# A change to a kernel

A Trainium2 kernel in raw Bass. Each change is traced through the code before it is run; then its result is given, and at the end why.

## The inputs

From the reference program:

~~~python
D_MODEL = 1024
BATCH = 1
SEQ = 512
DEPTH = 1
HEAD_DIM = 64
NSA_HEADS = 8
NSA_KV_HEADS = 2
SWA_HEADS = 8
SWA_KV_HEADS = 2
N_HEADS = NSA_HEADS + SWA_HEADS
MIX_WIDTH = N_HEADS * HEAD_DIM
CMP_LEN = 32
CMP_STRIDE = 16
CMP_HIDDEN = 128
SEL_LEN = 64
N_SEL = 16
NSA_WINDOW = 512
NSA_Q_BLOCK = 64
SWA_WINDOW = 128
SWA_Q_BLOCK = 128
D_FF = 2816
CONV_W = 3
PLE_DIM = 256
RMS_EPS = 1e-6
NEG_INF = -1e30
FORCE_BONUS = 1e6
NSA_Q_W = NSA_HEADS * HEAD_DIM
NSA_KV_W = NSA_KV_HEADS * HEAD_DIM
NSA_GATE_W = 3 * NSA_HEADS
SWA_Q_W = SWA_HEADS * HEAD_DIM
SWA_KV_W = SWA_KV_HEADS * HEAD_DIM
IN_SPLITS = [NSA_Q_W] + [NSA_KV_W] * 6 + [NSA_GATE_W, SWA_Q_W, SWA_KV_W, SWA_KV_W]
IN_WIDTH = sum(IN_SPLITS)
IN_SPLIT_POINTS = [int(v) for v in np.cumsum(IN_SPLITS)[:-1]]
DEPTH_2 = 2
CTX_LEN = 256
GRID_W = 64
N_MIXERS = 2
N_LAYERS_A = (DEPTH_2 + 1) // 2
N_LAYERS_B = DEPTH_2 // 2
BRANCH_WIDTH = D_MODEL
DA_HEAD_DIM = 64
DA_HEADS = BRANCH_WIDTH // (2 * DA_HEAD_DIM)
def setup_inputs(seed=0):
    out = dict(first_inputs(seed))
    for name, value in second_inputs(seed + 1).items():
        if name != "x":
            out[name + "_2"] = value
    return out
def setup_inputs(seed=0):
    import zlib
    import numpy as np
    out = dict(_drawn_inputs(seed))
    spreads = {}
    factors = {'cmp_pe_k': 8.0,
     'cmp_pe_v': 5.615,
     'attn_post_g': 3.562,
     'mlp_pre_g': 3.393,
     'conv_b': 8.0,
     'mlp_post_g': 5.152,
     'ada_b_2': 4.837,
     'pre_g_2': 3.731,
     'post_g_2': 4.706,
     'a_lambda_2': 3.996,
     'a_subln_g_2': 6.148,
     'b_qk_g_2': 8.0}
    for name, (base, spread) in spreads.items():
        noise = np.random.default_rng([zlib.crc32(name.encode()), seed]).standard_normal(out[name].shape)
        drawn = base * np.exp(spread * noise) if base else spread * noise
        out[name] = __import__('jax').numpy.asarray(drawn.astype(out[name].dtype))
    for name, factor in factors.items():
        out[name] = (out[name] * factor).astype(out[name].dtype)
    return out
~~~

## The kernel

This version passes the check below. Parts that the changes do not touch are left out, as marked.

~~~python
import math
import numpy as np
import concourse.bass as bass
from concourse import mybir
F32 = mybir.dt.float32
F32R = mybir.dt.float32r
I32 = mybir.dt.int32
ALU = mybir.AluOpType
ACT = mybir.ActivationFunctionType
AX = mybir.AxisListType
P = 128
S = 512
C = 256
D = 1024
KD = D // P
TX, TC = S // P, C // P
TA = TX + TC
T6 = TA * P
HD = 64
GD = 128
GROUPS, PER_G = 2, 4
NCMP, CMP_W = 31, 32
# ... lines 23 to 47 left out
    def up(self, event=None, by=1):
        self.n += by
        if event is not None:
            self.seen[event] = self.n
        return self.h, by
    def at(self, event):
        if self.known is None:
            return self.h, 1
        return self.h, self.known[self.name][event]
# ... lines 57 to 80 left out
class Memory:
    def __init__(self, nc, offset):
        self.nc, self.offset = nc, offset
    def tile(self, name, shape, dtype=F32):
        t = self.nc.alloc_sbuf_tensor_at(name, shape, dtype, offset=self.offset)
        self.offset += -(-4 * math.prod(shape[1:]) // 32) * 32
        return t
class Kernel:
    def __init__(self, nc, ins, outs, known):
        self.nc, self.ins, self.outs = nc, ins, outs
        self.sig = {n: Signal(nc, n, known) for n in SIGNALS}
# ... lines 92 to 103 left out
    def lay_memory(self):
        nc = self.nc
        self.ps = nc.alloc_psum_tensor("ps", [P, 8, 512], F32)
        m = Memory(nc, -(-nc.sbuf_base // 32) * 32)
        self.w_raw = m.tile("w_raw", [P, 2, 2, 512])
        self.w_hi, self.w_lo = m.tile("w_hi", [P, 2, KD, 512], F32R), m.tile("w_lo", [P, 2, KD, 512], F32R)
# ... lines 110 to 116 left out
        base = m.offset
# ... lines 118 to 121 left out
        after_h = m.offset
# ... lines 123 to 126 left out
        self.rows1 = Memory(nc, after_h).tile("rows1", [P, TX, D])
        self.y2 = Memory(nc, after_h + 4 * TX * D).tile("y2", [P, 2, D])
# ... lines 129 to 134 left out
        late = Memory(nc, at_k)
        self.x2, self.post1 = late.tile("x2", [P, TX, D]), late.tile("post1", [P, D])
# ... lines 137 to 158 left out
        late = Memory(nc, after_k)
        self.first_ff = late.tile("w_first_hi", [P, KD, 512], F32R), late.tile("w_first_lo", [P, KD, 512], F32R)
# ... lines 161 to 166 left out
        m = Memory(nc, after_h)
        self.h6 = m.tile("h6_hi", [P, KD, T6], F32R), m.tile("h6_lo", [P, KD, T6], F32R)
        after_h6 = m.offset
        self.prow, self.pcol = m.tile("p_rows", [P, TX, PE_IN]), m.tile("p_cols", [P, KP, S])
        self.wple, self.th = m.tile("w_ple", [P, KP, D]), m.tile("gate_tanh", [P, 2, 512])
# ... lines 172 to 178 stand in the diff
        assert m.offset <= after_h
        m = Memory(nc, base)
# ... lines 181 to 192 stand in the diff
        self.cosa, self.sina, self.lamt = m.tile("cos_a", [P, TX, HD // 2]), m.tile("sin_a", [P, TX, HD]), m.tile("lam", [P, 8])
# ... lines 194 to 200 stand in the diff
        self.gq, self.gk = tables.tile("gq", [P, GD]), tables.tile("gk", [P, GD])
        self.at8 = m.tile("p8_turned", [P, TA, 256])
        self.qcos, self.qsin = m.tile("q_cos", [P, TX, GD]), m.tile("q_sin", [P, TX, GD])
        self.v8 = m.tile("v8", [P, TA, 256])
        self.k8 = m.tile("k8_hi", [P, 2, T6], F32R), m.tile("k8_lo", [P, 2, T6], F32R)
        self.q8 = m.tile("q8_hi", [P, 2, 2, S], F32R), m.tile("q8_lo", [P, 2, 2, S], F32R)
# ... lines 207 to 214 left out
    def list_weights(self):
        ins, w = self.ins, []
# ... lines 217 to 238 left out
        for i in range(2):
            w.append((("q8", i), [(0, 512, b_in[:, i * 512:(i + 1) * 512])], 0, KD))
            c = D + 512 + i * 512
            w.append((("z8", i), [(0, 512, b_in[:, c:c + 512])], 0, KD))
# ... lines 243 to 254 stand in the diff
        return self.acc1[:, j, :, :] if (layer, j) < (0, EARLY_MOD) else self.acc
    def xin(self):
        return self.ins["x"].rearrange("(t p) d -> p t d", p=P)
    def ctx_in(self):
        return self.ins["ctx_2"].rearrange("(t p) d -> p t d", p=P)
    def row(self, v):
        return v.rearrange("(a n) -> a n", a=1).partition_broadcast(P)
# ... lines 262 to 266 left out
def sp_program(k, sp):
    s = k.sig
    for t in range(TX):
        sp.dma_start(k.rows1[:, t, :], k.xin()[:, t, :]).then_inc(*s[f"x_in{t}"].up("x", 16))
    pair = 0
    for tile, pieces, row0, chunks in k.weights:
        for q in range(0, chunks, 2):
# ... lines 274 to 276 left out
            for c0, n, src in pieces:
                rows = src[row0 + q * P:row0 + (q + 2) * P, :].rearrange("(c p) n -> p c n", p=P)
                sp.dma_start(k.w_raw[:, r, :, c0:c0 + n], rows).then_inc(*s[f"w_loaded{r}"].up(pair, 16))
            pair += 1
    sp.wait_ge(*s["prod"].at(("z8", 7)))
    sp.wait_ge(*s["gate_out"].at(2))
    sp.wait_ge(*s["x_out"].at(("7", TX - 1)))
    sp.dma_start(k.post9[:, :], k.row(k.gate_dram[2, :])).then_inc(*s["post9_in"].up("all", 16))
# ... lines 285 to 287 left out
def product_behind(tile):
    what = tile[0]
    if what == "kv":
        return ("kv", 0, 3) if tile[1] == 0 else ("v", TX - 1)
    if what in ("q", "ff"):
        return (*tile, 3)
    if what in ("o", "gate", "out1"):
        return (what, TX - 1, tile[1])
    if what == "out0":
        return (what, TA - 1, tile[1])
    if what == "down":
        return (*tile, TX - 1)
    if what == "head":
        return ("z", tile[1], 1)
    if what == "q8":
        return ("row8", 2 * tile[1] + 1, TX - 1)
    return ("kv8", TX + 1) if what == "kv8" else ("z8", 4 * tile[1] + 3)
# ... lines 305 to 314 left out
def pool_program(k, pool):
    s = k.sig
    pool.memset(k.ones[:, :], 1.0).then_inc(*s["ones_set"].up("ones"))
    for t in range(TX):
        if t % 2 == 0:
            pool.wait_ge(*s["rms"].at(("x1", t + 1)))
        pool.tensor_scalar(k.rows1[:, t, :], k.rows1[:, t, :], k.stat[:, 1, t:t + 1], None, ALU.mult).then_inc(*s["scaled"].up(("x1", t)))
    pair = 0
    for i, (tile, pieces, row0, chunks) in enumerate(k.weights):
        if i == 2:
# ... lines 325 to 342 stand in the diff
            if q == 0:
                s["w_split"].seen[tile] = s["w_split"].n
            pair += 1
# ... lines 346 to 352 left out
def pe_cols(k, pe, cols, tile, chunks, bank, c0, event, n=S):
# ... lines 354 to 357 left out
    m.then_inc(*k.sig["prod"].up(event))
def pe_rows(k, pe, cols, tile, chunks, t, bank, c0, n, event, out0=0, start=True, stop=True, k0=0):
    for c in range(chunks):
        if c % 2 == 0:
            pe.wait_ge(*split_at(k, tile, c))
        a = [x[:, k0 + c, t * P:(t + 1) * P] for x in cols]
        m = three(pe, k.ps[:, bank, out0:out0 + n], a, k.hl(tile, c, c0, n), start and c == 0, stop and c == chunks - 1)
    m.then_inc(*k.sig["prod"].up(event))
def pe_turn(k, pe, row, bank, g, event):
    for j in range(4):
        c = (4 * g + j) * P
        m = pe.transpose(k.ps[:, bank, j * P:(j + 1) * P], row[:, c:c + P], k.ident[:, :])
    m.then_inc(*k.sig["turn_ps"].up(event))
# ... lines 371 to 374 left out
class Quad:
# ... lines 376 to 386 left out
    def place(self, e):
        return self.slots[e // self.per_bank], (e % self.per_bank) * self.w
# ... lines 389 to 403 left out
HEAD_TILES = (0, 1, TX, TX + 1, 2, 3)
# ... lines 405 to 408 left out
def beside_units(hd):
    rows = [("row", hd + 1, t) for t in range(TA)] if hd < 7 else []
    return rows[0:TX] + [("z", hd, j) for j in range(2)] + rows[TX:]
def bank_order():
    units = [("row", 0, 3)]
# ... lines 414 to 430 left out
def beside8(n):
    pair, i = n // 8, n % 8
# ... lines 433 to 436 left out
    return ("out1", 0, i // 2 - 2), range(3 * (i % 2), 3 * (i % 2) + 3)
def done_beside8(n):
    if n == 0 or n > 28:
        return None
# ... lines 441 to 457 stand in the diff
OUT1_BANK = (5, 0, 2, 5)
def pe_program(k, pe):
    pe_block_one_attention(k, pe)
# ... lines 461 to 468 left out
def pe_block_one_attention(k, pe):
    s = k.sig
    pe.wait_ge(*s["consts"].at("all"))
    for t in range(TX):
        pe.wait_ge(*s["scaled"].at(("x1", t)))
        for g in range(2):
            if t >= 2:
                pe.wait_ge(*s["turn_lo"].at(("h1", t - 2, g)))
            pe_turn(k, pe, k.rows1[:, t, :], 4 + 2 * (t % 2) + g, g, ("h1", t, g))
    pe.wait_ge(*s["turn_lo"].at(("h1", TX - 1, 1)))
    for c in range(KD):
        if c % 2 == 0:
            pe.wait_ge(*split_at(k, ("kv", 0), c))
        for j in range(4):
            m = three(pe, k.ps[:, j, :], k.hl(("kv", 0), c, j * P, P), [x[:, c, :] for x in k.h1], c == 0, c == KD - 1)
            if c == KD - 1:
                m.then_inc(*s["prod"].up(("kv", 0, j)))
# ... lines 486 to 494 left out
    m.then_inc(*s["prod"].up("gcol"))
# ... lines 496 to 559 left out
    for e, c0 in q.heads(slot):
# ... lines 561 to 564 left out
def pe_quad_turn(k, pe, qs, q, i):
# ... lines 566 to 573 left out
    for e in range(PER_G):
# ... lines 575 to 577 left out
        else:
            slot, c0 = q.place(e)
# ... lines 580 to 603 left out
    for slot in slots_behind(qs, -1):
# ... lines 605 to 615 left out
def pe_mod_sum(k, pe, layer, j, bank, c0=0):
# ... lines 617 to 635 left out
def pe_project_out(k, pe):
    s = k.sig
    def turn_out(t):
        pe.wait_ge(*s["scaled"].at(("out1", t)))
        if t == 0:
            pe.wait_ge(*s["o_lo"].at(6 * TX - 1))
        for g in range(2):
            if t > 0:
                pe.wait_ge(*s["turn_lo"].at(("h2", t - 1, g)))
            pe_turn(k, pe, k.rows1[:, t, :], 6 + g, g, ("h2", t, g))
# ... lines 646 to 705 left out
def pe_gate(k, pe):
# ... lines 707 to 724 left out
    def turn_out(t):
        row = k.y4[:, t, :] if t < TX else k.ctx5[:, t - TX, :]
        pe.wait_ge(*s["scaled"].at(("h6", t)))
        for g in range(2):
            if not outs:
                pe.wait_ge(*(s["end_copied"].at(2) if g == 0 else s["pcol"].at(1)))
            else:
                pe.wait_ge(*s["turn_tmp"].at(("h6", outs[-1], g)))
            pe_turn(k, pe, row, 6 + g, g, ("h6", t, g))
        outs.append(t)
# ... lines 735 to 784 left out
    for unit in beside_units(hd):
        kind, h, t = unit
        bank, i = head_bank(k, unit), k.bank_order.index(unit)
# ... lines 788 to 830 left out
def pe_head_at(k, pe, hd, i, j):
# ... lines 832 to 838 left out
    for a, c in enumerate(head_turns(i)[j]):
        c0 = c * P if HEAD_TILES[i] < TX else (c - TX) * P
# ... lines 841 to 853 left out
def pe_heads(k, pe):
    s = k.sig
    for t in range(TA):
        if t == 3:
            pe.wait_ge(*s["turn_lo"].at(("h6", TX - 1, 1)))
# ... lines 859 to 863 left out
    for hd in range(8):
# ... lines 865 to 873 left out
        for n in range(12):
# ... lines 875 to 877 left out
            late = tile_behind(hd, n)
# ... lines 879 to 888 left out
        for _ in beside:
# ... lines 890 to 894 left out
def pe_out0(k, pe):
    s = k.sig
    def turn_out(t):
        pe.wait_ge(*s["scaled"].at(("out3", t)))
# ... lines 899 to 905 stand in the diff
            pe.wait_ge(*s["added"].at(("y3", t - 2)))
        for nh in range(2):
# ... lines 908 to 919 stand in the diff
    if before is not None:
        pe.wait_ge(*s["qk_lo"].at(before))
    for e in range(2):
        for a in range(2):
            m = pe.transpose(k.ps[:, 7, (2 * e + a) * P:(2 * e + a + 1) * P], x[:, e, a, :], k.ident[:, :])
    m.then_inc(*s["turned8"].up(event))
# ... lines 926 to 929 left out
def pe_product8(k, pe, unit, chunks):
    s, bank = k.sig, bank8(unit)
    for c in chunks:
# ... lines 933 to 936 left out
        if unit[0] == "row8":
            _, pair, t = unit
            tile, c0 = ("q8", pair // 2), pair % 2 * 256
            out, a = k.ps[:, bank, 0:256], [x[:, c, t * P:(t + 1) * P] for x in k.h6]
            b = k.hl(tile, c, c0, 256)
        elif unit[0] == "z8":
            tile, c0 = ("z8", unit[1] // 4), unit[1] % 4 * P
            out, a, b = k.ps[:, bank, :], k.hl(tile, c, c0, P), [x[:, c, 0:S] for x in k.h6]
        else:
            _, t, nh = unit
            tile = ("out1", nh)
            if c == 0:
                pe.wait_ge(*s["y_lo"].at(("g", 5)))
# ... lines 950 to 953 left out
        if c == KD - 1:
            m.then_inc(*s["prod"].up(unit))
def pe_scores8(k, pe, n):
# ... lines 957 to 963 stand in the diff
        pe.wait_ge(*s["exped"].at(n - 1))
    for i, (x, kk) in enumerate(((0, 0), (0, 1), (1, 0))):
        for b in range(2):
            m = pe.matmul(k.ps[:, b, 0:384], k.q8[x][:, pair % 2, e, t * P:(t + 1) * P], k.k8[kk][:, pair // 2, b * 384:(b + 1) * 384],
# ... lines 968 to 978 left out
def pe_values8(k, pe, i):
# ... lines 980 to 983 left out
    for c in range(TA):
        m = pe.matmul(k.ps[:, 2 + h % 2, i % 2 * 256:i % 2 * 256 + 256], k.v8[:, c, h // 4 * GD:(h // 4 + 1) * GD], k.at8[:, c, :],
                      start=c == 0, stop=c == TA - 1)
    m.then_inc(*s["valued"].up(i))
def pe_grouped(k, pe):
# ... lines 989 to 999 stand in the diff
    pe_turn8(k, pe, (0, 1), k.rot8, ("kv8", TX + 1))
    whole(("row8", 0, 3))
    pe_turn8(k, pe, (0, 3), k.rot8, (0, 1))
# ... lines 1003 to 1008 left out
        unit, chunks = beside8(n)
# ... lines 1010 to 1016 left out
def pe_out1(k, pe):
    s = k.sig
    def part(t, nh, chunks):
        for c in chunks:
            if c % 2 == 0:
                pe.wait_ge(*split_at(k, ("out1", nh), c))
            m = three(pe, k.ps[:, OUT1_BANK[t] + nh, :], [x[:, c, t * P:(t + 1) * P] for x in k.g8], k.hl(("out1", nh), c, 0, 512), c == 0, c == KD - 1)
            if c == KD - 1:
                m.then_inc(*s["prod"].up(("out1", t, nh)))
    pe_unit_turn8(k, pe, 31, 0)
    pe.wait_ge(*s["y_lo"].at(("g", 6)))
# ... lines 1028 to 1035 left out
    pe.wait_ge(*s["y_lo"].at(("g", 7)))
# ... lines 1037 to 1039 left out
    for t in range(2, TX):
        if t == 3:
            pe.wait_ge(*s["added"].at(("y4", 0)))
        for nh in range(2):
            part(t, nh, range(KD))
def act_turn(k, act, hi, bank, event, gain=None):
    s = k.sig
    act.wait_ge(*s["turn_ps"].at(event))
    if gain is None:
        act.activation(hi, k.chunks(bank), ACT.Copy, scale=1.0).then_inc(*s["turn_hi"].up(event))
# ... lines 1050 to 1053 left out
def act_turn_shifted(k, act, hi, tmp, bank, event, before, gain, shift):
    s = k.sig
    act.wait_ge(*s["turn_ps"].at(event))
    if before is not None:
        act.wait_ge(*s["turn_lo"].at(before))
# ... lines 1059 to 1064 left out
def act_squares(k, act, x, junk, i, event):
    act.activation(junk[:, :], x, ACT.Square, accum_out=k.halves[:, 0, i:i + 1]).then_inc(*k.sig["sq"].up(event))
def act_scale(k, act, out, x, i, event):
    act.activation(out, x, ACT.Copy, scale=k.stat[:, 1, i:i + 1]).then_inc(*k.sig["scaled"].up(event))
# ... lines 1069 to 1079 left out
    s, ins = k.sig, k.ins
# ... lines 1081 to 1115 left out
    for _ in early[0]:
# ... lines 1117 to 1128 left out
    for _ in range(2):
# ... lines 1130 to 1136 left out
    for _ in early[1]:
# ... lines 1138 to 1184 left out
        before = quad_of(qs, slot - SLOTS_P)
        act.wait_ge(*s["b_turned"].at((before.n, len(before.chunks) - 1)))
    for e, c0 in q.heads(slot):
# ... lines 1188 to 1193 left out
def act_quad_copy(k, act, qs, q, i):
    s, n = k.sig, turn_number(qs, q.n, i)
    rows = CMP_W if q.chunks[i][0] == "cmp" else P
# ... lines 1197 to 1199 left out
    act.copy(k.pt1[0:rows, n % 3, :], k.ps[0:rows, 4 + n % 2, :]).then_inc(*s["b_pt"].up(n))
# ... lines 1201 to 1212 left out
    for slot in slots_behind(qs, -1):
# ... lines 1214 to 1246 left out
def act_project_out(k, act):
    s = k.sig
    last = quads()[-1]
    act.wait_ge(*s["b_scored"].at(last.slots[-1]))
# ... lines 1251 to 1287 stand in the diff
    act.wait_ge(*s["x_out"].at(("1", TX - 1)))
    act.dma_start(k.conv[:, 0:3, :], k.ins["conv_w"]).then_inc(*s["conv_in"].up("all", 16))
    act.dma_start(k.conv[:, 3, :], k.ins["conv_b"]).then_inc(*s["conv_in"].up("all", 16))
    act.wait_ge(*s["conv_in"].at("all"))
    mod = None
    for j in range(N_FT):
        if j % 2 == 0 and j < N_FT - 1:
            mod = act_mod_loads(k, act, *GATE_UP_MOD[j // 2], 2)
        for e in range(2):
            f = 2 * j + e
            a_ps, u_ps, ce = k.ps[:, ff_bank(j, 2 * e), :], k.ps[:, ff_bank(j, 2 * e + 1), :], k.c[:, e, :]
            act.wait_ge(*s["prod"].at(("ff", j, 2 * e)))
# ... lines 1300 to 1303 left out
            act.activation(a_ps, ce, ACT.Square, scale=GELU_A).then_inc(*s["ff_sq"].up((j, e)))
# ... lines 1305 to 1318 left out
def act_down(k, act):
    s = k.sig
    act_mod_end(k, act, 0)
    act.wait_ge(*s["prod"].at(("ff", N_FT - 1, 3)))
    act.dma_start(k.post4[:, :], k.row(k.ins["mlp_post_g"])).then_inc(*s["post4_in"].up("all", 16))
# ... lines 1324 to 1326 left out
    for nh in range(2):
# ... lines 1328 to 1333 left out
        for t in range(TX):
            act.wait_ge(*s["prod"].at(("down", nh, 3, t)))
            half = k.y4[:, t, nh * 512:(nh + 1) * 512]
            act.activation(half, k.ps[:, t, :], ACT.Square, accum_out=k.squares_y[:, t, nh:nh + 1]).then_inc(*s["act_step"].up())
# ... lines 1338 to 1340 left out
def act_gate(k, act):
# ... lines 1342 to 1349 left out
    def turn_out(t):
        gain, shift = k.modulated(0, t)
        for g in range(2):
            ks = slice(4 * g, 4 * g + 4)
            act_turn_shifted(k, act, k.h6[0][:, ks, t * P:(t + 1) * P], k.tmp5[:, g, :], 6 + g, ("h6", t, g),
                             ("h6", outs[-1], g) if outs else None, gain[:, ks], shift[:, ks])
        outs.append(t)
# ... lines 1357 to 1399 left out
    bank = head_bank(k, ("row", hd, t))
# ... lines 1401 to 1416 left out
    for unit in beside_units(hd):
        kind, h, t = unit
        bank = head_bank(k, unit)
# ... lines 1420 to 1447 left out
def act_head_exp(k, act, hd, n):
# ... lines 1449 to 1462 left out
    act.activation(folded(k.p6[:, i % 2 if sub == 0 else 2, 0:w], bs), bank_view(k, bs, P, cols), ACT.Exp, bias=f[:, sub:sub + 1], scale=-1.0,
                   accum_out=f[:, 2 + sub:3 + sub]).then_inc(*s["head_exped"].up((hd, n)))
# ... lines 1465 to 1468 left out
    pair = i // 2
# ... lines 1470 to 1473 left out
def act_heads(k, act):
# ... lines 1475 to 1479 left out
    act.dma_start(k.p6[:, 0, 0:4 * HD], k.row(k.ins["a_lambda_2"])).then_inc(*s["tabs_in"].up("all", 16))
# ... lines 1481 to 1487 left out
    for hd in range(8):
# ... lines 1489 to 1492 left out
        for n in range(12):
            late = tile_behind(hd, n)
# ... lines 1495 to 1511 left out
            if hd == 7 and n >= 5:
                act.wait_ge(*s["prod"].at(("z", 7, 1)))
                if n == 11:
                    act.wait_ge(*s["head_y"].at(6))
                act.activation(k.h6[0][:, n - 5, :], k.y6[:, n - 5, :], ACT.Copy, scale=1.0).then_inc(*s["y_hi"].up(n - 5))
        for _ in beside:
# ... lines 1518 to 1523 left out
    act.activation(k.h6[0][:, 7, :], k.z6[:, :], ACT.Copy, scale=1.0).then_inc(*s["y_hi"].up(7))
def act_out0(k, act):
    s = k.sig
    act.wait_ge(*s["head_valued"].at((7, 2)))
    act.wait_ge(*s["x_out"].at(("4", TX - 1)))
    act.wait_ge(*s["gate_out"].at(2))
    act.dma_start(k.post7[:, 0, :], k.row(k.gate_dram[0, :])).then_inc(*s["post7_in"].up("all", 16))
    act.dma_start(k.post7[:, 1, :], k.row(k.gate_dram[1, :])).then_inc(*s["post7_in"].up("all", 16))
    for t in range(TX):
        act.dma_start(k.x7[:, t, :], k.x_dram[:, t, :]).then_inc(*s[f"x7_in{t}"].up("x", 16))
    act.dma_start(k.x7[:, TX:TA, :], k.ctx_in()).then_inc(*s["x7_in4"].up("x", 16))
    def turn_out(t):
        gain, shift = k.modulated(1, t)
        for g in range(2):
# ... lines 1538 to 1565 stand in the diff
    act.activation(hi.rearrange("p a (e n) -> p a e n", e=2), k.ps[:, 7, :].rearrange("p (e a n) -> p a e n", e=2, a=2), ACT.Copy,
                   scale=1.0).then_inc(*s["qk_hi"].up(event))
def act_read8(k, act, unit):
    s, bank = k.sig, bank8(unit)
    act.wait_ge(*s["prod"].at(unit))
    if unit[0] == "row8":
# ... lines 1572 to 1578 stand in the diff
    s, pair, e, t, f = k.sig, n // 8, n // 4 % 2, n % 4, k.st8[:, n % 4, :]
    act.wait_ge(*s["least"].at(n))
    if n >= 2:
        act.wait_ge(*s["turned"].at((n - 2, 1)))
    act.activation(folded(k.p8[:, n % 2, :], [0, 1]), bank_view(k, [0, 1], P, 384), ACT.Exp, bias=f[:, 1:2],
                   scale=k.ss8[:, pair % 2, 1, 2 * t + e:2 * t + e + 1], accum_out=f[:, 2:3]).then_inc(*s["exped"].up(n))
# ... lines 1585 to 1591 left out
             k.ps[:, 4, 0:P * len(c)].rearrange("p (c n) -> p c n", n=P)).then_inc(*s["pt"].up((n, j)))
def act_y8(k, act, h):
    s = k.sig
    act.wait_ge(*s["gated"].at(h))
# ... lines 1596 to 1616 stand in the diff
    query_turned(0, 1)
    act_read8(k, act, ("row8", 0, 3))
    query_turned(0, 3)
    for n in range(32):
# ... lines 1621 to 1625 left out
        unit = done_beside8(n)
# ... lines 1627 to 1632 left out
def act_out1(k, act):
# ... lines 1634 to 1638 left out
    for t in range(TX):
        act_add(k, act, "y4", t, k.x9, k.y9[:, t % 2, :], OUT1_BANK[t], None, ("out1", t, 1), None)
        act.wait_ge(*s["added"].at(("y4", t)))
        act.dma_start(out[:, t, :], k.x9[:, t, :]).then_inc(*s["out_out"].up(t, 16))
def dve_rsqrt_steps(k, dve, out, ssq, count, event):
# ... lines 1644 to 1646 left out
    if s["rms"].n > 0:
        dve.wait_ge(*s["rms"].now())
# ... lines 1649 to 1656 left out
    for i in range(3):
# ... lines 1658 to 1667 left out
        else:
            m.then_inc(*s["rms"].up(event))
        yield
def dve_rsqrt(k, dve, out, ssq, count, event):
    for _ in dve_rsqrt_steps(k, dve, out, ssq, count, event):
# ... lines 1673 to 1675 left out
def dve_turn(k, dve, hi, lo, bank, event, gain=None):
# ... lines 1677 to 1679 left out
        dve.tensor_tensor(lo, k.chunks(bank), hi, ALU.subtract).then_inc(*s["turn_lo"].up(event))
# ... lines 1681 to 1687 left out
    dve.tensor_tensor(lo, tmp.rearrange("p (k n) -> p k n", k=4), hi, ALU.subtract).then_inc(*s["turn_lo"].up(event))
# ... lines 1689 to 1714 left out
    for _ in dve_mod_steps(k, dve, 0, 0, 3):
# ... lines 1716 to 1741 left out
    for _ in dve_mod_steps(k, dve, 0, 1, 3):
# ... lines 1743 to 1808 left out
    for e, c0 in q.heads(slot):
# ... lines 1810 to 1816 left out
def dve_quad_scale(k, dve, qs, q):
# ... lines 1818 to 1828 left out
    for e in range(PER_G):
        slot, c0 = q.place(e)
# ... lines 1831 to 1840 left out
    for slot in slots_behind(qs, -1):
# ... lines 1842 to 1849 left out
        for slot in slots_behind(qs, q.n):
# ... lines 1851 to 1880 left out
def dve_mod_sum(k, dve, layer, j, bank, c0=0):
# ... lines 1882 to 1902 left out
    for name, event in loads:
# ... lines 1904 to 1909 left out
    dve.tensor_tensor(x[:, t, :], x[:, t, :], yt, ALU.add).then_inc(*s["added"].up((tag, t)))
def dve_last(k, dve, tag, t):
    dve.wait_ge(*k.sig["sq"].at((tag, "x", t)))
    dve_inverse_rms(k, dve, 2 * t + 3, 2 * t + 4, (tag, "x", t))
def dve_project_out(k, dve):
    s = k.sig
    def turn_out(t):
        for g in range(2):
            ks = slice(4 * g, 4 * g + 4)
            dve_turn(k, dve, *(x[:, ks, t * P:(t + 1) * P] for x in k.h1), 6 + g, ("h2", t, g), gain=k.gx[:, 1, ks])
# ... lines 1920 to 1957 left out
        for _ in dve_mod_steps(k, dve, *b, 3):
# ... lines 1959 to 1964 left out
def dve_gate(k, dve):
# ... lines 1966 to 1977 left out
    def turn_out(t):
        for g in range(2):
            ks = slice(4 * g, 4 * g + 4)
            dve_turn_shifted(k, dve, *(x[:, ks, t * P:(t + 1) * P] for x in k.h6), k.tmp5[:, g, :], ("h6", t, g))
# ... lines 1982 to 2012 left out
def dve_rope(k, dve, out, t1, t2, x, cos, sin, half):
    s = k.sig
    n = x.shape[1]
    shape = [P, n, half]
    a = sin.rearrange("p (o n) -> p o n", o=1)
    if s["dve_step"].n > 0:
        dve.wait_ge(*s["dve_step"].now())
    dve.tensor_tensor(t1.rearrange("p v (a n) -> p v a n", a=2), x.rearrange("p v (a n) -> p v a n", a=2),
                      cos.rearrange("p (o u n) -> p o u n", o=1, u=1).to_broadcast([P, n, 2, half]), ALU.mult)
    dve.tensor_tensor(t2[:, :, 0:half], x[:, :, half:2 * half], a[:, :, 0:half].to_broadcast(shape), ALU.mult)
    dve.tensor_tensor(t2[:, :, half:2 * half], x[:, :, 0:half], a[:, :, half:2 * half].to_broadcast(shape), ALU.mult).then_inc(*s["dve_step"].up())
    dve.wait_ge(*s["dve_step"].now())
    if len(out.shape) == 3:
        return dve.tensor_tensor(out, t1, t2, ALU.add)
    dve.tensor_tensor(out[:, :, 1, :], t1, t2, ALU.add).then_inc(*s["dve_step"].up())
    dve.wait_ge(*s["dve_step"].now())
    return dve.tensor_tensor(out[:, :, 0, :], t1, t2, ALU.add)
# ... lines 2030 to 2046 left out
    for unit in beside_units(hd):
        kind, h, t = unit
        bank = head_bank(k, unit)
# ... lines 2050 to 2091 left out
def dve_heads(k, dve):
# ... lines 2093 to 2108 left out
    for hd in range(8):
# ... lines 2110 to 2113 left out
        for n in range(12):
# ... lines 2115 to 2125 left out
            if hd == 7 and n >= 5:
                dve.wait_ge(*s["y_hi"].at(n - 5))
                dve.tensor_tensor(k.h6[1][:, n - 5, :], k.y6[:, n - 5, :], k.h6[0][:, n - 5, :], ALU.subtract).then_inc(*s["y_lo"].up(n - 5))
        for _ in beside:
# ... lines 2130 to 2134 left out
    dve.tensor_tensor(k.h6[1][:, 7, :], k.z6[:, :], k.h6[0][:, 7, :], ALU.subtract).then_inc(*s["y_lo"].up(7))
def dve_out0(k, dve):
    s = k.sig
    def turn_out(t):
        for g in range(2):
            ks = slice(4 * g, 4 * g + 4)
            dve_turn_shifted(k, dve, *(x[:, ks, t * P:(t + 1) * P] for x in k.h6), k.tmp7[:, g, :], ("h8", t, g))
    for t in range(TA):
        if t >= 2:
# ... lines 2144 to 2151 stand in the diff
    rstd = k.ssk[:, 1, 4 * i:4 * i + 4]
    dve.wait_ge(*s["raw_sq"].at(("kv8", 2 * i + 1)))
    dve_rsqrt(k, dve, rstd, k.ssk[:, 0, 4 * i:4 * i + 4], GD, ("kv8", i))
    dve.wait_ge(*s["rms"].at(("kv8", i)))
    dve.wait_ge(*s["raw_in"].at(2 * i + 1))
    for e in range(2):
        t, x = 2 * i + e, k.raw8[:, i, e, :, :]
        for a in range(2):
            m = dve.scalar_tensor_tensor(x[:, a, :], x[:, a, :], rstd[:, 2 * e + a:2 * e + a + 1], k.gk[:, :], ALU.mult, ALU.mult)
        if t < TX:
# ... lines 2162 to 2168 stand in the diff
            m.then_inc(*step.up())
def dve_turned8(k, dve, hi, lo, event):
    s = k.sig
    hi, lo = (x.rearrange("p a (e n) -> p a e n", e=2) for x in (hi, lo))
    dve.wait_ge(*s["qk_hi"].at(event))
    dve.tensor_tensor(lo, k.ps[:, 7, :].rearrange("p (e a n) -> p a e n", e=2, a=2), hi, ALU.subtract).then_inc(*s["qk_lo"].up(event))
def dve_read8(k, dve, unit):
    s, step, bank = k.sig, k.sig["dve_step"], bank8(unit)
    if unit[0] == "z8":
        h = unit[1]
        dve.wait_ge(*s["silu_th"].at(h))
        dve.scalar_tensor_tensor(k.z8[:, h, :], k.z8[:, h, :], 1.0, k.ps[:, bank, :], ALU.add, ALU.mult).then_inc(*s["silu"].up(h))
        return
    _, pair, t = unit
    half = GD // 2
    x = k.ps[:, bank, 0:256].rearrange("p (a n) -> p a n", a=2)
    cos, sin = (y[:, t:t + 1, :] for y in (k.qcos, k.qsin))
    out, other = k.rot8[:, t % 2, :, :], k.rot8b
    dve.wait_ge(*s["raw_sq"].at((pair, t)))
    if t % 2 == 0 and (pair, t) != (0, 0):
        dve.wait_ge(*s["turned8"].at((pair, 1) if t == 2 else (pair - 1, 3)))
    dve.wait_ge(*step.now())
    dve.wait_ge(*s["roped8"].now())
    dve.tensor_tensor(out, x, cos.to_broadcast([P, 2, GD]), ALU.mult)
    dve.tensor_tensor(other[:, :, 0:half], x[:, :, half:GD], sin[:, :, 0:half].to_broadcast([P, 2, half]), ALU.mult)
    dve.tensor_tensor(other[:, :, half:GD], x[:, :, 0:half], sin[:, :, half:GD].to_broadcast([P, 2, half]), ALU.mult).then_inc(*step.up())
    dve.wait_ge(*step.now())
    dve.tensor_tensor(out, out, other[:, :, :], ALU.add).then_inc(*s["roped8"].up((pair, t)))
def dve_most8(k, dve, n):
    s, pair, e, t, f = k.sig, n // 8, n // 4 % 2, n % 4, k.st8[:, n % 4, :]
    if n % 8 == 0:
        dve.wait_ge(*s["rms"].at(("q8", pair)))
# ... lines 2201 to 2203 left out
    dve.tensor_scalar(f[:, 1:2], f[:, 0:1], k.ss8[:, pair % 2, 1, 2 * t + e:2 * t + e + 1], -1.0, ALU.mult, ALU.mult).then_inc(*s["least"].up(n))
# ... lines 2205 to 2210 left out
def dve_gate8(k, dve, h):
# ... lines 2212 to 2214 left out
    dve.scalar_tensor_tensor(k.z8[:, h, :], k.ps[:, 2 + h % 2, :], 0.5, k.z8[:, h, :], ALU.mult, ALU.mult).then_inc(*s["gated"].up(h))
def dve_y8(k, dve, h):
    s = k.sig
    dve.wait_ge(*s["y_hi"].at(("g", h)))
    dve.tensor_tensor(k.g8[1][:, h, :], k.z8[:, h, :], k.g8[0][:, h, :], ALU.subtract).then_inc(*s["y_lo"].up(("g", h)))
def dve_roots8(k, dve, pair):
    x = k.ss8[:, pair % 2, :, :]
    return dve_rsqrt_steps(k, dve, x[:, 1, :], x[:, 0, :], GD, ("q8", pair))
def dve_grouped(k, dve):
# ... lines 2224 to 2231 stand in the diff
                      k.gq[:, :].rearrange("p (o a n) -> p o a n", o=1, a=2).to_broadcast([P, TX, 2, half]), ALU.mult)
    gains = k.gq[:, :].rearrange("p (o n) -> p o n", o=1)
    dve.tensor_tensor(k.qsin[:, :, 0:half], k.sinb[:, :, 0:half], gains[:, :, half:GD].to_broadcast([P, TX, half]), ALU.mult)
    dve.tensor_tensor(k.qsin[:, :, half:GD], k.sinb[:, :, half:GD], gains[:, :, 0:half].to_broadcast([P, TX, half]), ALU.mult).then_inc(*step.up())
    def key_turned(t):
        dve_turned8(k, dve, *(x[:, :, (t - 1) * P:(t + 1) * P] for x in k.k8), ("kv8", t))
    def query_turned(pair, t):
        dve_turned8(k, dve, *(x[:, pair % 2, :, (t - 1) * P:(t + 1) * P] for x in k.q8), (pair, t))
# ... lines 2240 to 2247 stand in the diff
    query_turned(0, 1)
    dve_read8(k, dve, ("row8", 0, 3))
    for _ in dve_roots8(k, dve, 0):
# ... lines 2251 to 2256 left out
        unit = done_beside8(n)
# ... lines 2258 to 2319 left out
    ins = {n: nc.dram_tensor("in_" + n, a.shape, mybir.dt.from_np(a.dtype), kind="ExternalInput").ap()
           for n, a in arrays.items()}
# ... lines 2322 to 2329 left out
    for _ in range(2):
# ... lines 2331 to 2334 left out
~~~

## The check

Each version is built for the chip and then run in the instruction-level simulator with its race detector on. The run must end, and the outputs must be finite and agree with the reference within bounds. A version can fail by a data race, a semaphore race, a deadlock, NaN or inf, wrong values, a read of memory that it has not written, or a refusal by the build. The simulator fills memory that was never written with NaN and refuses most reads of bytes that still belong to an earlier tile.

## Change 1, to the kernel above

~~~diff
--- before.py
+++ after.py
@@ -172,7 +172,7 @@
         self.ctx5, self.junk5 = m.tile("ctx5", [P, TC, D]), m.tile("junk5", [P, D])
         self.x4b, self.tmp5 = m.tile("x4b", [P, D]), m.tile("tmp5", [P, 2, 512])
         m = Memory(nc, base)
-        self.rows6 = Memory(nc, base).tile("rows6", [P, TA, D])
+        self.rows6 = Memory(nc, base).tile("rows6", [P, 2, D])
         self.y6, self.p6 = m.tile("y6", [P, 7, T6]), m.tile("p6", [P, 3, T6])
         self.v6, self.z6 = m.tile("v6", [P, 2, TA, P]), m.tile("z6", [P, T6])
         self.rot, self.rot2 = m.tile("rot6", [P, 4, 2, HD]), m.tile("rot6b", [P, 4, HD])
@@ -181,12 +181,15 @@
         self.g8hi = m.tile("g8_hi", [P, 8, S], F32R)
         self.z8 = Memory(nc, m.offset).tile("z8", [P, 8, S])
         self.g8 = self.g8hi, m.tile("g8_lo", [P, 8, S], F32R)
-        self.raw8 = Memory(nc, m.offset).tile("raw8", [P, 3, 2, 2, GD])
         self.p8 = m.tile("p8", [P, 2, T6])
         self.rot8, self.rot8b = m.tile("rot8", [P, 2, 2, GD]), m.tile("rot8b", [P, 2, GD])
         self.junk8, self.st8 = m.tile("junk8", [P, GD]), m.tile("st8", [P, 4, 8])
-        self.ss8, self.ssk = m.tile("ss8", [P, 2, 2, 8]), m.tile("ssk", [P, 2, 12])
+        self.ss8 = m.tile("ss8", [P, 2, 2, 8])
         assert m.offset <= after_h
+        m = Memory(nc, base + 8 * D)
+        self.junkk, self.ssk = m.tile("junk_k", [P, GD]), m.tile("ssk", [P, 2, 12])
+        m = Memory(nc, after_h - 32768)
+        self.first_kv8 = m.tile("w_kv8_hi", [P, KD, 512], F32R), m.tile("w_kv8_lo", [P, KD, 512], F32R)
         m = Memory(nc, after_h6)
         self.q6, self.k6 = m.tile("q6", [P, 2, 2, T6], F32R), m.tile("k6_hi", [P, 2, 2, T6], F32R)
         self.k6lo, self.at6 = m.tile("k6_lo", [P, 2, 2, T6], F32R), m.tile("p6_turned", [P, TA, 256])
@@ -194,7 +197,10 @@
         self.st6 = m.tile("st6", [P, 4, 8])
         m = Memory(nc, after_h6)
         self.x7, self.post7 = m.tile("x7", [P, TA, D]), m.tile("post7", [P, 2, D])
+        late = Memory(nc, m.offset)
         self.y7, self.tmp7 = m.tile("y7", [P, 2, D]), m.tile("tmp7", [P, 2, 512])
+        self.raw8, self.rotk, self.rotkb = late.tile("raw8", [P, 3, 2, 2, GD]), late.tile("rotk", [P, 2, GD]), late.tile("rotkb", [P, 2, GD])
+        assert late.offset <= m.offset - 4096
         m = Memory(nc, after_h6)
         tables = Memory(nc, m.offset)
         self.cosb, self.sinb = tables.tile("cos_b", [P, TX, GD // 2]), tables.tile("sin_b", [P, TX, GD])
@@ -243,12 +249,16 @@
         for nh in range(2):
             w.append((("out1", nh), [(0, 512, ins["w_out_2"][1][:, nh * 512:(nh + 1) * 512])], 0, KD))
         self.weights = w
-        self.slot = {name: i % 2 for i, (name, *_) in enumerate(w)}
+        self.own = {("ff", 0): self.first_ff, ("kv8",): self.first_kv8}
+        turns = [name for name, *_ in w if name not in self.own]
+        self.slot = {name: i % 2 for i, name in enumerate(turns)}
+        self.before_in_slot = {name: turns[i - 2] if i >= 2 else None for i, name in enumerate(turns)}
     def hl(self, tile, k, c0, n):
-        if tile == ("ff", 0):
-            return tuple(x[:, k, c0:c0 + n] for x in self.first_ff)
-        s = self.slot[tile]
-        return self.w_hi[:, s, k, c0:c0 + n], self.w_lo[:, s, k, c0:c0 + n]
+        return tuple(x[:, k, c0:c0 + n] for x in self.place(tile))
+    def place(self, tile):
+        if tile in self.own:
+            return self.own[tile]
+        return self.w_hi[:, self.slot[tile], :, :], self.w_lo[:, self.slot[tile], :, :]
     def pieces(self, layer, j):
         return self.piece1 if (layer, j) < (0, EARLY_MOD) else self.piece
     def accs(self, layer, j):
@@ -325,18 +335,23 @@
             pool_zero_keys(k, pool)
         width = max(c0 + n for c0, n, _ in pieces)
         for q in range(0, chunks, 2):
-            r, slot = pair % 2, i % 2
+            r = pair % 2
             raw = k.w_raw[:, r, :, 0:width]
-            hi, lo = k.w_hi[:, slot, q:q + 2, 0:width], k.w_lo[:, slot, q:q + 2, 0:width]
-            if tile == ("ff", 0):
-                hi, lo = (x[:, q:q + 2, 0:width] for x in k.first_ff)
+            hi, lo = (x[:, q:q + 2, 0:width] for x in k.place(tile))
             pool.wait_ge(*s[f"w_loaded{r}"].at(pair))
-            if q == 0 and tile == ("ff", 0):
-                pool.wait_ge(*s["o_lo"].at(6 * TX - 1))
-            elif q == 0 and i >= 2:
-                pool.wait_ge(*s["prod"].at(product_behind(k.weights[i - (4 if tile == ("ff", 2) else 2)][0])))
-            if q == 0 and tile == ("ff", 1):
-                pool.wait_ge(*s["rms"].at(("y1", "x", TX - 1)))
+            if q == 0:
+                if tile == ("ff", 0):
+                    pool.wait_ge(*s["o_lo"].at(6 * TX - 1))
+                elif tile == ("kv8",):
+                    pool.wait_ge(*s["y_lo"].at(7))
+                elif k.before_in_slot[tile] is not None:
+                    pool.wait_ge(*s["prod"].at(product_behind(k.before_in_slot[tile])))
+                if tile == ("ff", 1):
+                    pool.wait_ge(*s["rms"].at(("y1", "x", TX - 1)))
+                if tile == ("q8", 0):
+                    pool.wait_ge(*s["rms"].at(("y3", "x", TA - 1)))
+                if tile == ("z8", 0):
+                    pool.wait_ge(*s["roped8"].at(("kv8", TX + 1)))
             pool.tensor_scalar(hi, raw, 1.0, 0.0, ALU.mult, ALU.add).then_inc(*s["pool_step"].up())
             pool.wait_ge(*s["pool_step"].now())
             pool.tensor_tensor(lo, raw, hi, ALU.subtract).then_inc(*s["w_split"].up(pair))
@@ -441,17 +456,15 @@
     unit, chunks = beside8(n - 1)
     return unit if chunks[-1] == KD - 1 else None
 def bank8_order():
-    units = [("kv8", TX), ("kv8", TX + 1)] + [("row8", 0, t) for t in range(TX)]
+    units = [("row8", 0, t) for t in range(TX)]
     for n in range(32):
         unit, chunks = beside8(n)
         if chunks[0] == 0:
             units.append(unit)
     return units
 def bank8(unit):
-    return unit[1] if unit[0] == "kv8" and unit[1] < TX else 5 + bank8_order().index(unit) % 2
+    return (4, 5, 0, 1, 2, 3)[unit[1]] if unit[0] == "kv8" else 5 + bank8_order().index(unit) % 2
 def read8(unit):
-    if unit[0] == "kv8":
-        return [("v8", unit[1])]
     return [("roped8", unit[1:])] if unit[0] == "row8" else [("silu", unit[1])]
 def key_turns(j):
     return range(0, 4) if j == 0 else range(4, TA)
@@ -899,7 +912,7 @@
         for g in range(2):
             if t > 0:
                 pe.wait_ge(*s["turn_tmp"].at(("h8", t - 1, g)))
-            pe_turn(k, pe, k.rows6[:, t, :], 6 + g, g, ("h8", t, g))
+            pe_turn(k, pe, k.rows6[:, t % 2, :], 6 + g, g, ("h8", t, g))
     pe.wait_ge(*s["y_lo"].at(7))
     for t in range(TA):
         if t >= 2:
@@ -908,12 +921,13 @@
             pe_rows(k, pe, k.h6, ("out0", nh), KD, t, 2 * (t % 2) + nh, 0, 512, ("out0", t, nh))
             if t >= 2 and nh == 0:
                 turn_out(t - 2)
-    turn_out(TA - 2)
     for t in range(TX):
         pe.wait_ge(*s["turn_lo"].at(("h8", t, 1)))
-        pe.wait_ge(*s["added"].at(("y3", TA - 2 + t // 2)))
-        pe_rows(k, pe, k.h6, ("kv8",), KD, t, t, 0, 512, ("kv8", t))
-    turn_out(TA - 1)
+        if t == 2:
+            pe.wait_ge(*s["added"].at(("y3", TA - 2)))
+        pe_rows(k, pe, k.h6, ("kv8",), KD, t, bank8(("kv8", t)), 0, 512, ("kv8", t))
+        if t in (0, 2):
+            turn_out(TA - 2 + t // 2)
 def pe_turn8(k, pe, event, x, before):
     s = k.sig
     pe.wait_ge(*s["roped8"].at(event))
@@ -957,7 +971,7 @@
     s, pair, e, t = k.sig, n // 8, n // 4 % 2, n % 4
     if n == 0:
         pe.wait_ge(*s["qk_lo"].at(("kv8", TX + 1)))
-        pe.wait_ge(*s["v8"].at(3))
+        pe.wait_ge(*s["v8"].at(TA - 1))
     if n % 8 in (0, 2):
         pe.wait_ge(*s["qk_lo"].at((pair, n % 8 + 1)))
     if n > 0:
@@ -989,11 +1003,16 @@
     s = k.sig
     def whole(unit):
         pe_product8(k, pe, unit, range(KD))
-    for t in (TX, TX + 1):
-        pe.wait_ge(*s["turn_lo"].at(("h8", TA - 1, 1)))
+    for t in range(TX, TA):
+        pe.wait_ge(*s["turn_lo"].at(("h8", t, 1)))
+        pe.wait_ge(*s["added"].at(("y3", TA - 1)))
         pe_rows(k, pe, k.h6, ("kv8",), KD, t, bank8(("kv8", t)), 0, 512, ("kv8", t))
-        pe_turn8(k, pe, ("kv8", 1 if t == TX else 3), k.raw8[:, t - TX, :, :, :], None if t == TX else ("kv8", 1))
+        if t == TX:
+            pe.wait_ge(*s["turn_tmp"].at(("h8", TA - 1, 1)))
+            pe_turn8(k, pe, ("kv8", 1), k.raw8[:, 0, :, :, :], None)
+    pe.wait_ge(*s["v8"].at(1))
     whole(("row8", 0, 0))
+    pe_turn8(k, pe, ("kv8", 3), k.raw8[:, 1, :, :, :], ("kv8", 1))
     whole(("row8", 0, 1))
     pe_turn8(k, pe, ("kv8", TX + 1), k.raw8[:, 2, :, :, :], ("kv8", 3))
     whole(("row8", 0, 2))
@@ -1251,37 +1270,40 @@
     act.dma_start(k.post1[:, :], k.row(k.ins["attn_post_g"])).then_inc(*s["post1_in"].up("all", 16))
     for t in range(TX):
         act.dma_start(k.x2[:, t, :], k.xin()[:, t, :]).then_inc(*s[f"x2_in{t}"].up("x", 16))
+    def rows(t):
+        return k.rows1[:, t, :]
     def turn_out(t):
         for g in range(2):
             act_turn(k, act, k.h1[0][:, 4 * g:4 * g + 4, t * P:(t + 1) * P], 6 + g, ("h2", t, g), gain=k.gx[:, 1, 4 * g:4 * g + 4])
     for t in range(TX):
         if t >= 2:
             turn_out(t - 2)
-        act_add(k, act, "y1", t, k.x2, k.y2[:, t % 2, :], 2 * (t % 2), k.rows1, ("o", t, 1), "out1")
+        act_add(k, act, "y1", t, k.x2, k.y2[:, t % 2, :], 2 * (t % 2), rows, ("o", t, 1), "out1")
         act.wait_ge(*s["added"].at(("y1", t)))
         act.dma_start(k.x_dram[:, t, :], k.x2[:, t, :]).then_inc(*s["x_out"].up(("1", t), 16))
     turn_out(TX - 2)
-    act_last(k, act, "y1", TX - 1, k.x2, k.rows1, "out1")
+    act_last_squares(k, act, "y1", TX - 1, k.x2, rows)
+    act_last_scale(k, act, "y1", TX - 1, k.x2, rows, "out1")
     turn_out(TX - 1)
 def act_add(k, act, tag, t, x, yt, bank, rows, prod, scaled):
     s = k.sig
     before = rows is not None and t > 0
     if before:
         act.wait_ge(*s["added"].at((tag, t - 1)))
-        act_squares(k, act, x[:, t - 1, :], rows[:, t - 1, :], 2 * (t - 1) + 3, (tag, "x", t - 1))
+        act_squares(k, act, x[:, t - 1, :], rows(t - 1), 2 * (t - 1) + 3, (tag, "x", t - 1))
     act.wait_ge(*s["prod"].at(prod))
     if t >= 2:
         act.wait_ge(*s["added"].at((tag, t - 2)))
     act_squares(k, act, k.ps[:, bank:bank + 2, :].rearrange("p b n -> p (b n)"), yt, 2 * t, (tag, "y", t))
     if before:
         act.wait_ge(*s["rms"].at((tag, t)))
-        act_scale(k, act, rows[:, t - 1, :], x[:, t - 1, :], 2 * t + 1, (scaled, t - 1))
-def act_last(k, act, tag, t, x, rows, scaled):
-    s = k.sig
-    act.wait_ge(*s["added"].at((tag, t)))
-    act_squares(k, act, x[:, t, :], rows[:, t, :], 2 * t + 3, (tag, "x", t))
-    act.wait_ge(*s["rms"].at((tag, "x", t)))
-    act_scale(k, act, rows[:, t, :], x[:, t, :], 2 * t + 3, (scaled, t))
+        act_scale(k, act, rows(t - 1), x[:, t - 1, :], 2 * t + 1, (scaled, t - 1))
+def act_last_squares(k, act, tag, t, x, rows):
+    act.wait_ge(*k.sig["added"].at((tag, t)))
+    act_squares(k, act, x[:, t, :], rows(t), 2 * t + 3, (tag, "x", t))
+def act_last_scale(k, act, tag, t, x, rows, scaled):
+    act.wait_ge(*k.sig["rms"].at((tag, "x", t)))
+    act_scale(k, act, rows(t), x[:, t, :], 2 * t + 3, (scaled, t))
 def act_gate_up(k, act):
     s = k.sig
     act.wait_ge(*s["turn_ps"].at(("h2", TX - 1, 1)))
@@ -1538,28 +1560,40 @@
             ks = slice(4 * g, 4 * g + 4)
             act_turn_shifted(k, act, k.h6[0][:, ks, t * P:(t + 1) * P], k.tmp7[:, g, :], 6 + g, ("h8", t, g),
                              ("h8", t - 1, g) if t > 0 else None, gain[:, ks], shift[:, ks])
+    def rows(t):
+        return k.rows6[:, t % 2, :]
     for t in range(TA):
         if t >= 2:
             turn_out(t - 2)
-        act_add(k, act, "y3", t, k.x7, k.y7[:, t % 2, :], 2 * (t % 2), k.rows6, ("out0", t, 1), "out3")
+        act_add(k, act, "y3", t, k.x7, k.y7[:, t % 2, :], 2 * (t % 2), rows, ("out0", t, 1), "out3")
+        if t == 2:
+            act.wait_ge(*s["x_out"].at(("7", 1)))
+            act.dma_start(k.cosb[:, :, :], k.ins["cos_b"]).then_inc(*s["tabb_in"].up("all", 16))
+            act.dma_start(k.sinb[:, :, :], k.ins["sin_b"]).then_inc(*s["tabb_in"].up("all", 16))
+            act.dma_start(k.gq[:, :], k.row(k.ins["b_qk_g_2"][0:GD])).then_inc(*s["tabb_in"].up("all", 16))
+            act.dma_start(k.gk[:, :], k.row(k.ins["b_qk_g_2"][GD:2 * GD])).then_inc(*s["tabb_in"].up("all", 16))
         if t < TX:
             act.wait_ge(*s["added"].at(("y3", t)))
             act.dma_start(k.x_dram[:, t, :], k.x7[:, t, :]).then_inc(*s["x_out"].up(("7", t), 16))
+    act_last_squares(k, act, "y3", TA - 1, k.x7, rows)
     turn_out(TA - 2)
-    act_last(k, act, "y3", TA - 1, k.x7, k.rows6, "out3")
+    act_last_scale(k, act, "y3", TA - 1, k.x7, rows, "out3")
+    act.wait_ge(*s["x_out"].at(("7", TX - 1)))
+    for t in range(2):
+        act_keys8(k, act, t)
     turn_out(TA - 1)
 def act_keys8(k, act, t):
     s, bank = k.sig, bank8(("kv8", t))
     act.wait_ge(*s["prod"].at(("kv8", t)))
     act.copy(k.raw8[:, t // 2, t % 2, :, :], k.ps[:, bank, 0:256].rearrange("p (a n) -> p a n", a=2)).then_inc(*s["raw_in"].up(t))
-    act_squares8(k, act, bank, k.ssk[:, 0, 2 * t:2 * t + 2], ("kv8", t))
+    act_squares8(k, act, bank, k.junkk, k.ssk[:, 0, 2 * t:2 * t + 2], ("kv8", t))
     act.copy(k.v8[:, t, :], k.ps[:, bank, 256:512]).then_inc(*s["v8"].up(t))
-def act_squares8(k, act, bank, out, event):
+def act_squares8(k, act, bank, junk, out, event):
     s = k.sig
     for a in range(2):
         if s["raw_sq"].n > 0:
             act.wait_ge(*s["raw_sq"].now())
-        act.activation(k.junk8[:, :], k.ps[:, bank, a * GD:(a + 1) * GD], ACT.Square, accum_out=out[:, a:a + 1]).then_inc(*s["raw_sq"].up(event))
+        act.activation(junk[:, :], k.ps[:, bank, a * GD:(a + 1) * GD], ACT.Square, accum_out=out[:, a:a + 1]).then_inc(*s["raw_sq"].up(event))
 def act_turned8(k, act, hi, event):
     s = k.sig
     act.wait_ge(*s["turned8"].at(event))
@@ -1572,7 +1606,7 @@
         _, pair, t = unit
         if pair >= 2:
             act.wait_ge(*s["exped"].at(8 * pair - 9))
-        act_squares8(k, act, bank, k.ss8[:, pair % 2, 0, 2 * t:2 * t + 2], unit[1:])
+        act_squares8(k, act, bank, k.junk8, k.ss8[:, pair % 2, 0, 2 * t:2 * t + 2], unit[1:])
     else:
         act.activation(k.z8[:, unit[1], :], k.ps[:, bank, :], ACT.Tanh, scale=0.5).then_inc(*s["silu_th"].up(unit[1]))
 def act_exp8(k, act, n):
@@ -1596,21 +1630,16 @@
     act.activation(k.g8[0][:, h, :], k.z8[:, h, :], ACT.Copy, scale=1.0).then_inc(*s["y_hi"].up(("g", h)))
 def act_grouped(k, act):
     s = k.sig
-    act.wait_ge(*s["turn_lo"].at(("h8", TA - 1, 1)))
-    act.wait_ge(*s["x_out"].at(("7", TX - 1)))
-    act.dma_start(k.cosb[:, :, :], k.ins["cos_b"]).then_inc(*s["tabb_in"].up("all", 16))
-    act.dma_start(k.sinb[:, :, :], k.ins["sin_b"]).then_inc(*s["tabb_in"].up("all", 16))
-    act.dma_start(k.gq[:, :], k.row(k.ins["b_qk_g_2"][0:GD])).then_inc(*s["tabb_in"].up("all", 16))
-    act.dma_start(k.gk[:, :], k.row(k.ins["b_qk_g_2"][GD:2 * GD])).then_inc(*s["tabb_in"].up("all", 16))
     def key_turned(t):
         act_turned8(k, act, k.k8[0][:, :, (t - 1) * P:(t + 1) * P], ("kv8", t))
     def query_turned(pair, t):
         act_turned8(k, act, k.q8[0][:, pair % 2, :, (t - 1) * P:(t + 1) * P], (pair, t))
-    for t in range(TA):
+    for t in range(2, TA):
         act_keys8(k, act, t)
-    key_turned(1)
+        if t == TX:
+            key_turned(1)
+    act_read8(k, act, ("row8", 0, 0))
     key_turned(3)
-    act_read8(k, act, ("row8", 0, 0))
     act_read8(k, act, ("row8", 0, 1))
     key_turned(TX + 1)
     act_read8(k, act, ("row8", 0, 2))
@@ -2144,8 +2173,10 @@
             turn_out(t - 2)
         dve_add(k, dve, "y3", t, k.x7, k.y7[:, t % 2, :], 2 * (t % 2), k.post7[:, t // TX, :], t > 0,
                 (("post7_in", "all"), (f"x7_in{min(t, TX)}", "x")))
+    dve_last(k, dve, "y3", TA - 1)
     turn_out(TA - 2)
-    dve_last(k, dve, "y3", TA - 1)
+    dve.wait_ge(*s["tabb_in"].at("all"))
+    dve_keys8(k, dve, 0)
     turn_out(TA - 1)
 def dve_keys8(k, dve, i):
     s, step = k.sig, k.sig["dve_step"]
@@ -2162,7 +2193,7 @@
             m.then_inc(*step.up())
             if s["roped8"].n > 0:
                 dve.wait_ge(*s["roped8"].now())
-            m = dve_rope(k, dve, x, k.rot8[:, 0, :, :], k.rot8b[:, :, :], x, k.cosb[:, t, :], k.sinb[:, t, :], GD // 2)
+            m = dve_rope(k, dve, x, k.rotk[:, :, :], k.rotkb[:, :, :], x, k.cosb[:, t, :], k.sinb[:, t, :], GD // 2)
         if e == 1:
             m.then_inc(*s["roped8"].up(("kv8", t)))
         elif t < TX:
@@ -2224,8 +2255,6 @@
     s = k.sig
     step = s["dve_step"]
     half = GD // 2
-    dve.wait_ge(*s["tabb_in"].at("all"))
-    dve_keys8(k, dve, 0)
     dve.tensor_scalar(k.gq[:, :], k.gq[:, :], GD ** -0.5, None, ALU.mult).then_inc(*s["gq_ready"].up("gq"))
     dve.wait_ge(*s["gq_ready"].at("gq"))
     dve.tensor_tensor(k.qcos[:, :, :].rearrange("p t (a n) -> p t a n", a=2), k.cosb[:, :, :].rearrange("p t (o n) -> p t o n", o=1).to_broadcast([P, TX, 2, half]),
@@ -2240,8 +2269,8 @@
     dve_keys8(k, dve, 1)
     key_turned(1)
     dve_keys8(k, dve, 2)
+    dve_read8(k, dve, ("row8", 0, 0))
     key_turned(3)
-    dve_read8(k, dve, ("row8", 0, 0))
     dve_read8(k, dve, ("row8", 0, 1))
     key_turned(TX + 1)
     dve_read8(k, dve, ("row8", 0, 2))
~~~

### Trace

1. Hunks in order.
 - Memory: `rows6` shrinks from `TA` rows to 2. `raw8` leaves the `g8_lo` place. `junkk`/`ssk` go to base+8192 and `first_kv8` to `after_h - 32768`. `raw8`, `rotk`, `rotkb` overlay `y7`.
 - Weights: `own`, `slot`, `before_in_slot`, `place`; Pool's waits are rewritten, with new ones for `kv8`, `q8 0`, `z8 0`.
 - Banks: `kv8` uses (4,5,0,1,2,3); `bank8_order` loses `kv8`.
 - PE: `kv8` products interleave with the last two turns; waits on `added`, `turn_tmp`, `v8`.
 - ACT: `rows` becomes a function, `act_last` is split, table DMAs move to t == 2, keys 0 and 1 move into out0.
 - DVE: `dve_last` and `dve_keys8(0)` move earlier; the row8 read comes before `key_turned(3)`.

2. Room at `base`. The earlier layout's `y6`, `p6`, `v6`, `z6`, `rot`, `rot2` take 21504+9216+6144+3072+2048+1024 = 43008 bytes under an assert, so `after_h - base` is at least 43008. `first_kv8` is 2 x 16384, starting at base+10240 or later. `rows6` 8192 + `junkk` 512 + `ssk` 96 ends at base+8800. They are disjoint.

3. Does the `kv8` split overwrite live head data? Pool waits `s["y_lo"].at(7)`, DVE's last head subtract, which reads `z6` after the last values. `y6`, `p6`, `v6`, `z6` feed that chain and are finished. In the other direction, `p8`, `rot8`, `junk8`, `ss8`, `z8` overlay the kv8 weights. The first writer is ACT's `act_squares8` for row8 (0,0), after `prod` of that unit, which PE issues after kv8 5; the Trainium skill's TensorE page states that matmuls start and complete in program order. `rot8` follows through `raw_sq`. `g8_hi` over `junkk`/`ssk` is written only after `gated`, past `dve_keys8(2)`.

4. `rows6` with two slots. In iteration t, ACT writes `rows(t-1)`, whose earlier content is row t-3. PE's turn of t-3 was awaited through `turn_ps` in ACT's iteration t-1. Trips: t=3 writes slot 0 after turn 0; t=5 writes slot 0 (row 4) after turn 2; the last squares write slot 1 (row 5) after `turn_out(3)` in iteration 5. No overwrite before a read.

5. Bytes from `after_h6`: `x7` 0–24576, `post7` to 32768, `y7` to 40960, `tmp7` to 45056. `raw8` 32768–38912, `rotk` to 39936, `rotkb` to 40960. The assert reads 40960 <= 40960 and holds.
 - `raw8[0]` and `raw8[1]` lie in `y7[0]`, `raw8[2]` and the scratch in `y7[1]`. ACT waited `added` (y3,5) in `act_last_squares`; DVE waited `sq` (y3,x,5), which follows it.
 - In the `q8` view, `raw8[0:2]` is the hi half of pair 1, and `raw8[2]`, `rotk`, `rotkb` are the lo half of pair 0 (36864–40960). `query_turned(0, 1)` writes there after `qk_hi` (0,1), behind `turned8` of (kv8,5). `rotk` was last used for t=3. Safe.

6. Tables: 1024+2048+512+512 = 4096 bytes, exactly `x7[0]`. At t == 2 ACT waits `x_out` ("7",1), and stores 2 and 3 are not yet issued, so the count cannot be met by them. Does `act_scale` of `x7[0]` still read when the DMA starts? Queue order alone would not settle that. In iteration 2 `turn_out(0)` waited `turn_ps`, which PE raises after `scaled` (out3,0), so the read has completed.

7. `v8[0]`, `v8[1]` occupy 10240–12288, in `x7[2]`; the later four lie in `x7[3]`. ACT waits `x_out` ("7",TX-1) before `act_keys8`. DVE's `qsin` at 8192–10240 also lies in `x7[2]`, and `tabb_in` no longer implies store 2. But `dve_keys8(0)` waits `raw_sq`/`raw_in` of kv8 1, which ACT raises after that wait. Ordered. `k8` over `x7[4:6]` comes after `turned8`; PE got there past `turn_tmp` (h8,5,1), hence past the last scale.

8. PSUM.
 - kv8 0, 1 go to banks 4, 5, which out0 does not use; PE has passed `y_lo` 7.
 - kv8 2, 3 go to banks 0, 1, last held by out0 4: `added` (y3,4) is awaited at t == 2.
 - kv8 4, 5 go to banks 2, 3: `added` (y3,5).
 - The turn of (kv8,1) in bank 7 waits `turn_tmp` (h8,5,1); DVE's shifted subtract reads `tmp`, not PSUM. Bank 6 for row8 (0,1) is covered by the same wait.
 - Row8 (0,0) in bank 5 waits `v8` at 1, ACT's last read of kv8 1.
 - Scores in 0, 1, values in 2, 3 and turned probabilities in 4 come after `v8` at 5.

9. Is there a cycle at the end of out0? PE: kv8 0, turn 4, kv8 1, kv8 2, turn 5, kv8 3. ACT: squares 5, turn 4, scale 5, keys 0 and 1, turn 5. DVE: last, turn 4, keys pair 0, turn 5. Turn 4 needs `scaled` 4 from `act_add(5)`. Scale 5 needs `rms` (y3,x,5), which DVE makes before its turn 4. Keys 0 and 1 need kv8 0 and 1, issued before PE waits for `scaled` 5. DVE's keys pair 0 needs ACT's keys and `tabb_in`, whose DMAs ACT issues at t == 2. No cycle.

10. The grouped part. PE: kv8 4, turn8 (kv8,1), kv8 5, row8 0, turn8 (kv8,3), row8 1, turn8 (kv8,5). ACT: keys 2, 3, 4, turned 1, key 5, read row 0, turned 3. DVE: keys pair 1, turned 1, keys pair 2, read row 0, turned 3. Turn8 (kv8,3) needs `qk_lo` (kv8,1), which comes first on DVE. Row8 0 needs `q8 0`; Pool waits `prod` of out0 and `rms` (y3,x,5), both earlier. `z8 0` waits `roped8` (kv8,5), needing neither `z8` nor anything behind it. No cycle.

11. Slots. With `ff 0` and `kv8` removed, `turns[i - 2]` is the previous tile in the slot: `q8 0` follows out0 0, `z8 0` follows out0 1, `q8 1` follows `q8 0`. If the two o tiles directly precede `ff 0`, as the old index i - 4 suggests, `ff 1` now follows o 0. Parity between `ff 0` and `kv8` flips, but `hl` and Pool both use `place`. Whether other left-out lines use `k.slot`, and whether `lay_memory` runs before `list_weights`, is left out.

12. Neighbours. `junkk` is written twice per unit with a `raw_sq` wait between. `ssk` is written by ACT before DVE reads it under `raw_sq`. In `dve_rope`, `rotk` reuse is ordered by `dve_step`. `gk` is read after `tabb_in`, `gq` scaled after it. All new operands are SBUF or PSUM on ACT and DVE; Pool touches SBUF only.

13. No fault found. The riskiest new access is the early table DMA over `x7[0]`, closed by `x_out` ("7",1) and the `turn_ps` wait of `turn_out(0)`; next is `qsin` over `x7[2]`, closed through `raw_in`. The forecast is a pass, with the unseen lines as residual risk.

Verdict before the run: it passes the check (chance of passing: 83 in 100).

### Result

The version passed the check. It also gave the right result on a Trainium2 chip.

## Why change 1 passed

A near version failed with a semaphore race:

~~~text
SemaphoreRace: Activation (I-13165) waits for semaphore $139 x_out >= 160, which can be met by Activation (I-13091) (incremented it to 144), Activation (I-13099) (incremented it to 160) and also by Activation (I-13122) (incremented it to 176), Activation (I-13147) (incremented it to 192): on hardware the wait may pass after either.
~~~

From that version to this one:

~~~diff
--- before.py
+++ after.py
@@ -1566,5 +1566,6 @@
         if t >= 2:
             turn_out(t - 2)
-        if t == TX:
+        act_add(k, act, "y3", t, k.x7, k.y7[:, t % 2, :], 2 * (t % 2), rows, ("out0", t, 1), "out3")
+        if t == 2:
             act.wait_ge(*s["x_out"].at(("7", 1)))
             act.dma_start(k.cosb[:, :, :], k.ins["cos_b"]).then_inc(*s["tabb_in"].up("all", 16))
@@ -1572,5 +1573,4 @@
             act.dma_start(k.gq[:, :], k.row(k.ins["b_qk_g_2"][0:GD])).then_inc(*s["tabb_in"].up("all", 16))
             act.dma_start(k.gk[:, :], k.row(k.ins["b_qk_g_2"][GD:2 * GD])).then_inc(*s["tabb_in"].up("all", 16))
-        act_add(k, act, "y3", t, k.x7, k.y7[:, t % 2, :], 2 * (t % 2), rows, ("out0", t, 1), "out3")
         if t < TX:
             act.wait_ge(*s["added"].at(("y3", t)))
~~~

The riskiest place is the early table load. `cosb`, `sinb`, `gq` and `gk` take 4096 bytes at `after_h6`, exactly `x7[0]`, whose store to `x_dram` must have read it first. What guards this is `act.wait_ge(*s["x_out"].at(("7", 1)))` under `if t == 2:`, standing after `act_add` and before the store of row 2. With only stores 0 and 1 issued, the count cannot reach 160 unless both have finished.

The near version had the same wait under `if t == TX:`, after all four stores were issued. Its message says the wait for `x_out >= 160` can be met by I-13091 and I-13099 (to 144 and 160) and also by I-13122 and I-13147 (to 176 and 192); these are stores 0 and 1, then 2 and 3, since `("7", 1)` stands at 160 and each store adds 16.

The rule is in the message and in the Trainium skill's DMA page: completion is not FIFO per issuing engine, and DMAs in flight on one semaphore can fill each other's counts.

The block also moved behind `act_add`, but the race did not call for that: what removes it is the earlier trip, and `turn_out(0)` already stands before `act_add` in trip 2. ACT's own read of `x7[0]` is closed by `turn_out(0)` in trip 2, whose `turn_ps` wait lies behind `scaled` (out3, 0). `x7[2]` and `x7[3]` wait for the full count at `("7", TX - 1)`.

The trace in hindsight. One statement is false, without effect on the forecast: step 1 says that `raw8` leaves the `g8_lo` place, but the old line laid it at `m.offset` after `g8_lo`, in the place of `p8`; it is `z8` that shares the place of `g8_lo`. Step 6 decided it: "stores 2 and 3 are not yet issued, so the count cannot be met by them" is the very property that the near version lacked. Recounted and right: 43008 bytes in step 2, 40960 in step 5, 4096 in step 6, `v8[0:2]` at 10240–12288 in step 7, and the bank and queue orders of steps 8 to 10. Step 8 rests on left-out bodies of the shifted turn, and step 11 on the left-out weight list and on unseen uses of `slot`; the pass settles those for the simulator, and the stated chip run gave the right result.

To carry over. When a wait on part of a DMA count guards reused memory, check which later DMAs on the same semaphore have already been issued where the wait stands; the wait is exact if each later one is ordered after the wait, or after the DMAs that it counts have finished.
